# A change to a kernel

A Trainium2 kernel in raw Bass. Each change is traced through the code before it is run; then its result is given, and at the end why.

## The inputs

From the reference program:

~~~python
D_MODEL = 1024
BATCH = 1
SEQ = 256
DEPTH = 1
CONV_CH = D_MODEL // 2
CONV_K = 31
CONV_GROUPS = 8
POOL_CH = D_MODEL // 2
POOL_WINDOWS = (2, 4, 8, 16)
N_POOL_GROUPS = len(POOL_WINDOWS)
POOL_GROUP_CH = POOL_CH // N_POOL_GROUPS
POOL_GROUP_OUT = D_MODEL // N_POOL_GROUPS
N_BRANCH = 2
COL_A_VAL = CONV_CH
COL_A_GATE = 2 * CONV_CH
COL_POOL = 2 * CONV_CH + POOL_CH
COL_GATE_A = COL_POOL + D_MODEL
IN_COLS = COL_POOL + N_BRANCH * D_MODEL
D_FF = ((8 * D_MODEL // 3 + 127) // 128) * 128
FFN_K = 3
ALPHA = (2.0 * DEPTH) ** 0.25
BETA = (8.0 * DEPTH) ** -0.25
LN_EPS = 1e-5
N_MOD = 6
DEPTH_2 = 2
N_MIXERS = 3
GDN_DK = 128
GDN_DV = 128
GDN_HEADS = D_MODEL // GDN_DK
GDN_CONV = 4
GDN_CHUNK = 64
GDN_QK = GDN_HEADS * GDN_DK
GDN_V = GDN_HEADS * GDN_DV
GDN_IN = 2 * GDN_QK + 2 * GDN_V + 2 * GDN_HEADS
MOBA_DH = 128
MOBA_HEADS = D_MODEL // MOBA_DH
MOBA_BLOCK = 256
MOBA_TOPK = 3
MOBA_QBLOCK = 16
ROPE_THETA = 500000.0
ROPE_DIMS = MOBA_DH // 4
RET_DK = 256
def setup_inputs(seed=0):
    out = dict(first_inputs(seed))
    for name, value in second_inputs(seed + 1).items():
        if name != "x":
            out[name + "_2"] = value
    return out
def setup_inputs(seed=0):
    import zlib
    import numpy as np
    out = dict(_drawn_inputs(seed))
    spreads = {}
    factors = {'b_ada': 8.0,
     'b_dw_a': 8.0,
     'ln_a_g': 8.0,
     'ln_a_b': 49.013,
     'pool_scale': 8.0,
     'b_dw_f': 8.0,
     'a_norm_g_2': 22.712}
    for name, (base, spread) in spreads.items():
        noise = np.random.default_rng([zlib.crc32(name.encode()), seed]).standard_normal(out[name].shape)
        drawn = base * np.exp(spread * noise) if base else spread * noise
        out[name] = jnp.asarray(drawn.astype(out[name].dtype))
    for name, factor in factors.items():
        out[name] = (out[name] * factor).astype(out[name].dtype)
    return out
~~~

## The kernel

This version passes the check below. Parts that the changes do not touch are left out, as marked.

~~~python
from contextlib import ExitStack
import numpy as np
import concourse.bass as bass
from concourse import mybir
F = mybir.dt.float32
FR = mybir.dt.float32r
ALU = mybir.AluOpType
ACT = mybir.ActivationFunctionType
AX = mybir.AxisListType
P = 128
S = 256
D = 1024
# ... lines 13 to 108 left out
def delta_order(do):
# ... lines 110 to 141 left out
    for k in range(8):
# ... lines 143 to 148 left out
        elif k == 1:
            do["kback"](0)
        elif k == 2:
            do["kk"](0)
        elif k == 3:
            do["kback"](1)
# ... lines 155 to 171 stand in the diff
    tile(14, [step], [step, then("solve", 0)])
    tile(15, [step, then("state", 0)], [step])
    tile(16, [step, then("carry", 0)], [step, then("vturn", 1), then("vturn", 3)])
    tile(17, [step], [then("solve", 2)])
    tile(18, [], [then("solve", 1)])
    tile(19, [then("qk", 0)], [then("state", 1)])
    tile(20, [then("attnT", 0), then("carry", 1)], [then("qk", 1)])
    tile(21, [then("o", 0), then("solve", 3)], [then("attnT", 1)])
    tile(22, [then("o", 1)], [then("gate", 0, 1)])
    tile(23, [then("qk", 2)], [then("gturn", 0), then("gturn", 1), then("attnT", 2)])
    do["last"]()
    do["gout"](0)
    do["qk"](3)
    do["o"](2)
    do["gout"](1)
    do["attnT"](3)
# ... lines 188 to 197 left out
SHARED = {"first_norm": ("xbn", "xmv", "xrs", "xstat", "xn_v", "xT_v"), "first_act": ("silu_c", "xsd", "xn_a", "xT_a"),
# ... lines 199 to 201 left out
          "rule_pe": ("kturn_mm", "kback_mm", "kk", "lowT_mm", "turnT_mm", "P_mm", "T_mm", "TT_mm", "rv_mm", "vn_mm", "state_mm",
# ... lines 203 to 218 left out
    def up(self, name, key=0):
        chain = SEM_OF.get(name, name)
        n = self.count[chain] = self.count.get(chain, 0) + 1
        if self.counting:
            assert (name, key) not in self.place, (name, key)
            self.place[name, key] = n
        assert self.place[name, key] == n, (name, key)
        return self.sem(name), 1
    def at(self, name, key=0):
        return self.sem(name), 1 if self.counting else self.place[name, key]
# ... lines 229 to 233 left out
    def wait_ge(self, sem, value):
        if self.passed.get(sem.name, 0) < value:
            self.passed[sem.name] = value
            self.g.wait_ge(sem, value)
class Counting:
    def wait_ge(self, sem, value):
        return self
    def then_inc(self, sem, value):
        return self
# ... lines 243 to 246 left out
def program(nc, wts, head, vecs, csts, rows, xtok, xT, low_dram, inv_dram, out):
    with ExitStack() as ctx:
# ... lines 249 to 254 left out
        eps = sb("eps", [P, 24])
# ... lines 256 to 270 left out
        B = [sb(f"B{i}", [P, NC, S]) for i in range(6)]
        st = sb("st", [P, 2, S])
        ev = sb("ev", [P, 4, S])
        Z = sb("Z", [P, 24 * 256])
# ... lines 275 to 285 left out
        ident, b_ada, c_col = first[:, 0:P], first[:, P:P + 48], first[:, P + 48:P + 56]
        marks = Marks(sem)
        up, at = marks.up, marks.at
# ... lines 289 to 297 left out
        s_tm = [sem(f"s_tm{q}") for q in range(2)]
# ... lines 299 to 306 left out
        def quad(b):
            return bank[b][:, :].rearrange("p (i s) -> p i s", i=4)
# ... lines 309 to 323 left out
        qb, kb, vb = B[2], B[3], B[4]
        pba = bank[7][:, 0:32].rearrange("p (c n) -> p c n", c=2)
        beta, gg, gcol, nbeg, ex, ax, rl, egc, kdec = (smv(o) for o in (0, 16, 32, 48, 96, 112, 128, 144, 160))
        gr = Z[:, 0:2048].rearrange("p (c n s) -> p c n s", c=2, n=8)
# ... lines 328 to 330 left out
        kd = Z[:, 5120:6144].rearrange("p (g i s) -> p g i s", g=2, i=4)
        tm, tT, rv, vn = groups(B[0]), groups(B[1]), groups(h), groups(vb)
        ktm, og = tT, tT
        lm = crow[:, :].rearrange("p (c i s) -> p c i s", c=2, i=4)
# ... lines 335 to 340 stand in the diff
        def two(t, u):
            q, i = u // 2, u % 2 * 2
            return t.rearrange("p (c q) i s -> p c q i s", c=2)[:, :, q, i:i + 2, :]
        def turned_out(nid, k):
# ... lines 345 to 371 left out
        def sync(g, s):
# ... lines 373 to 375 left out
            for i in range(len(PLAN)):
# ... lines 377 to 392 left out
                if PLAN[i][0] == "gdn" and PLAN[i][1] in DELTA_AT:
                    what, q = DELTA_AT[PLAN[i][1]]
                    if what == "low":
                        s.wait_ge(*at("low", (0, q)))
                        s.wait_ge(*at("low", (1, q)))
                        for b in range(8):
                            d = slice(16 * b, 16 * b + 16)
# ... lines 400 to 402 left out
                        s.wait_ge(s_low[q], 128)
                        g.dma_start(blk_low[:, q, :], low_dram[q].rearrange("n b i j -> (n b) (i j)")).then_inc(s_blk[q], 16)
                    elif what == "inv":
                        s.wait_ge(*at("inv", (q, 15)))
# ... lines 407 to 418 stand in the diff
                    v = slice(512 * n, 512 * n + 512)
                    g.dma_start(out[c, :, v], ofin[:, c, v]).then_inc(s_out, 16)
            s.wait_ge(s_out, 64)
        def gpsimd(g, s):
            g.memset(idle[:, :].bitcast(F), 1.0).then_inc(*up("fill", "idle"))
            g.memset(ones[:, 0, :], 1.0 / 1024).then_inc(*up("fill", "1024"))
            g.memset(ones[:, 1, :], 1.0 / 512).then_inc(*up("fill", "512"))
            g.memset(ones[:, 2, :], 1.0).then_inc(*up("fill", "one"))
            g.memset(eps[:, 0:1], LN_EPS).then_inc(*up("fill", "eps"))
# ... lines 428 to 435 stand in the diff
                for _ in range(n):
                    g.matmul(bank[b][:, 0:S], idle[:, 0:P], idle[:, :], start=True, stop=True, skip_group_check=True)
            def three(o, wh, wl, xh, xl, first, last, flip=False):
                for n, (a, b) in enumerate(((wh, xh), (wh, xl), (wl, xh))):
                    l, r = (b, a) if flip else (a, b)
                    m = g.matmul(o, l, r, start=first and n == 0, stop=last and n == 2, skip_group_check=True)
# ... lines 442 to 547 left out
            for c in range(2):
# ... lines 549 to 552 left out
                m.then_inc(*up("turned", ("ya", c)))
# ... lines 554 to 569 left out
            def turn_out(nid):
                for half in range(2):
# ... lines 572 to 575 left out
                    m.then_inc(*up("turned", (nid, half)))
# ... lines 577 to 605 left out
            def turn_tok(nid, c, frees):
                for half in range(2):
# ... lines 608 to 612 left out
                    m.then_inc(*up("turned", (nid, c, half)))
# ... lines 614 to 681 left out
            def take_bank(*out_by):
                b, was = core_bank.take(out_by)
                s.wait_ge(*at(*was))
                return b
# ... lines 686 to 694 left out
            def z(k):
# ... lines 696 to 698 left out
                if k == 0:
                    s.wait_ge(*at("capped", (0, 1)))
# ... lines 701 to 705 left out
            def ba():
                for c in range(2):
                    for k in range(8):
                        s.wait_ge(*at("hl", ("x2", k)))
# ... lines 710 to 740 left out
            def kturn(q):
                for c in range(2):
                    b = take_bank("ktm", (c, q))
                    s.wait_ge(*at("ksilu", 4 * q + 3))
                    four_turned(b, lambda i: kb[:, 4 * q + i, c * P:c * P + P]).then_inc(*up("kturn_mm", (c, q)))
            def kback(q):
                for c in range(2):
                    b = take_bank("kback", (c, q))
                    s.wait_ge(*at("ktm", (c, q)))
                    four_turned(b, lambda i: ktm[:, 2 * c + q, i, :]).then_inc(*up("kback_mm", (c, q)))
            def kk(q):
                for c in range(2):
                    sl = slice(c * P, c * P + P)
                    b = take_bank("low", (c, q))
                    s.wait_ge(*at("kback", (c, q)))
                    four(b, lambda i: kb[:, 4 * q + i, sl], lambda i: kb[:, 4 * q + i, sl]).then_inc(*up("kk", (c, q)))
            def lowT(q):
                for c in range(2):
                    b = take_bank("lowT", (c, q))
                    s.wait_ge(*at("low", (c, q)))
# ... lines 761 to 771 stand in the diff
                pm_slot[r] = n_pm[0] % 2
                n_pm[0] += 1
                s.wait_ge(*at("lowT", (r // 2, r % 2)))
                s.wait_ge(*turned(lv - 1, r))
                four(b, lambda i: lt[:, r, i, :], lambda i: tm[:, r, i, :]).then_inc(*up("P_mm", (lv, r)))
            def level_t(lv, r):
                x = pm[:, pm_slot[r]]
                s.wait_ge(*(at("TT", (lv - 1, r)) if lv > 4 else at("turnT", (r // 2, r % 2))))
                if lv < 6:
                    b = take_bank("T", (lv, r))
                    s.wait_ge(*at("P", (lv, r)))
                    four(b, lambda i: tT[:, r, i, :], lambda i: x[:, i, :]).then_inc(*up("T_mm", (lv, r)))
                b = take_bank("TT", (lv, r))
                s.wait_ge(*at("P", (lv, r)))
                four(b, lambda i: x[:, i, :], lambda i: tT[:, r, i, :]).then_inc(*up("TT_mm", (lv, r)))
            def vturn(r):
# ... lines 788 to 791 left out
            def solve(r):
# ... lines 793 to 796 left out
            def state(q):
                b = take_bank("state", q)
# ... lines 799 to 801 left out
            def carry(q):
                b = take_bank("r1", q)
                s.wait_ge(*at("state", q))
                four(b, lambda i: kb[:, 4 * q + i, P:2 * P], lambda i: ss[:, q, i, :]).then_inc(*up("carry_mm", q))
            def qk(u):
# ... lines 807 to 812 left out
                m.then_inc(*up("qk", u))
            def attnT(u):
# ... lines 815 to 828 left out
            def o(u):
# ... lines 830 to 835 left out
                s.wait_ge(*at("attnT", u))
# ... lines 837 to 843 left out
            def gturn(u):
                b, x = take_bank("gl", u), two(og, u)
                s.wait_ge(*at("gated", u))
                for n in range(4):
                    m = g.transpose(bank[b][:, n * P:n * P + P], x[:, n % 2, n // 2, :], ident)
                m.then_inc(*up("gturn_mm", u))
            def residual_in():
# ... lines 851 to 853 left out
                for k in range(8):
                    carry_in("x2", k)
            def gout(k):
                for n, cs in [(k, (0, 1) if k < 5 else (0,))] + ([(5, (1,)), (6, (1,)), (7, (1,))] if k == 7 else []):
                    rows_out_of("gout", n, (fh if n < 4 else hh)[:, n, :], (fl if n < 4 else hl)[:, n, :], at("gl", n // 2), cs,
                                n == 7)
# ... lines 860 to 867 stand in the diff
            def qk_tile(n):
                if n > 3:
                    free = at(*ATT_FREE["tile", n])
                else:
# ... lines 872 to 883 left out
            def turned(hd):
# ... lines 885 to 887 left out
                g.transpose(bank[b][:, 0:P], p0[:, hd, :], ident)
                g.transpose(bank[b][:, P:2 * P], pr[:, hd, 0:P], ident)
                g.transpose(bank[b][:, 2 * P:3 * P], pr[:, hd, P:2 * P], ident).then_inc(*up("probT_mm", hd))
# ... lines 891 to 941 left out
        def scalar(g, s):
            def high(j):
                if j < len(UNITS):
# ... lines 945 to 947 left out
                    g.activation(hi[:, j % SPLIT, :], raw[:, PLACE[j] % RAW, :], ACT.Copy).then_inc(*up("hi", j))
            n_table = [0]
            def table(f):
                s.wait_ge(*at("fill", "one"))
                g.activation(dummy[:, n_table[0]:n_table[0] + 1], ones[:, 2, 0:1], f)
                n_table[0] += 1
            def scale_x(k):
                g.activation(xs[:, k, :], xa[:, k, :], ACT.Copy, scale=ALPHA1).then_inc(*up("xs", (n_xs[0], k)))
# ... lines 956 to 961 left out
            s.wait_ge(*at("fill", "eps2"))
            for c in range(2):
                s.wait_ge(*at("xmv", c))
                g.activation(xrs[:, c:c + 1], xmv[:, 2 * c + 1:2 * c + 2], ACT.Sqrt, bias=eps[:, 0:1]).then_inc(*up("xsd", c))
            s.wait_ge(*at("xstat"))
            g.activation(xt[:, 0, :], xt[:, 0, :], ACT.Identity, scale=xrs[:, 0:1], bias=xnm).then_inc(*up("xn_a"))
            for b in (0, 2):
                s.wait_ge(*at("xT_mm", b))
                g.activation(xh[:, 2 * b:2 * b + 2, :].rearrange("p a b -> p (a b)"), bank[4 + b][:, :],
                             ACT.Copy).then_inc(*up("xT_a", b))
# ... lines 972 to 983 left out
            def diagonals(n):
                for _ in range(TAPS_AT[n]):
                    i = PE_TAPS[tap_n[0]]
                    tap_n[0] += 1
                    for t in range(4):
# ... lines 989 to 993 left out
                        g.activation(d, ident, ACT.Copy, scale=V("w_dw_a", t * 31 + i)).then_inc(*up("diag", (i, t)))
# ... lines 995 to 1000 left out
            for t in range(4):
                s.wait_ge(*at("acc", ("inb", t // 2)))
                g.activation(up_pad[:, t, 16:272], acc(4, t), ACT.Copy).then_inc(*up("pool_in", t))
# ... lines 1004 to 1014 left out
            for n in range(8):
                if n == 2:
                    high(UNIT["pool", 0] + AHEAD)
                    diagonals(6)
                    for i in range(8):
                        s.wait_ge(*(at("unit", UNIT["pool", 0]) if i == 7 else at("yb_mm", i)))
                        g.activation(yb[:, i, :], bank[6 + i % 2][:, 0:S], ACT.Copy,
                                     scale=V("pool_scale", i)).then_inc(*up("yb", i))
# ... lines 1023 to 1051 left out
            for n in range(8):
                s.wait_ge(*at("merged", n))
                g.activation(hh[:, n, :], mg[:, n, :], ACT.Copy).then_inc(*up("merged_hi", n))
# ... lines 1055 to 1059 left out
            def normed(nid):
                for c in range(2):
                    s.wait_ge(*at("tmv", (nid, c)))
                g.activation(frs, fmv[:, :, 1:2], ACT.Sqrt, bias=eps[:, 0:1]).then_inc(*up("tsd", nid))
# ... lines 1064 to 1067 left out
            def affine(nid, k, gain, bias, o):
                s.wait_ge(*at("turned", (nid, k // 4)))
                g.activation(o[:, k, :], turned_out(nid, k), ACT.Identity, scale=gain(k), bias=bias(k)).then_inc(*up("n_a", (nid, k)))
            def turned_high(nid, gain, bias, o):
                def high_part(k):
                    s.wait_ge(*at("n_v" if k in H2_V else "n_a", (nid, k)))
                    g.activation(hh[:, k, :], o[:, k, :], ACT.Copy).then_inc(*up("hh", (nid, k)))
# ... lines 1075 to 1090 left out
            def ffn(kup, kdown, conv):
                for j in range(FF):
                    for half in (0, 1):
# ... lines 1094 to 1105 left out
                        else:
                            g.activation(e, p, ACT.Copy if half else ACT.Silu).then_inc(*up("ff_out", (kup, t)))
# ... lines 1108 to 1110 left out
                    g.activation(fh[:, j % 4, :], ev[:, (2 * j) % 4, :], ACT.Copy).then_inc(*up("f_hi", (kup, j)))
# ... lines 1112 to 1118 left out
            def norm_tokens(nid, gain, bias, j):
                def deviation(c):
                    s.wait_ge(*at("tmv", (nid, c)))
                    g.activation(frs[:, c, :], fmv[:, c, 1:2], ACT.Sqrt, bias=eps[:, 0:1]).then_inc(*up("tsd", (nid, c)))
# ... lines 1123 to 1126 left out
                def affine(c):
                    s.wait_ge(*at("turned", (nid, c, 1)))
# ... lines 1129 to 1132 left out
                def high_part(c, p):
                    a, b = PARTS[p]
                    s.wait_ge(*at("n_v" if a < 4 else "n_a", (nid, b - 1, c)))
                    g.activation(hh[:, a:b, c * P:c * P + P], xa[:, a:b, c * P:c * P + P], ACT.Copy).then_inc(*up("hh", (nid, p, c)))
# ... lines 1137 to 1152 left out
            def ffn_tokens(kup, kdown, kr):
# ... lines 1154 to 1158 left out
                for j in range(4, FF):
                    for half in (0, 1):
                        t, n = 2 * j + half, j + half * FF
                        high(UNIT[kup, n] + AHEAD)
                        if t == 8:
                            for c in range(2):
                                s.wait_ge(*at("f4_mm", (kup, c)))
                                g.activation(fh[:, :, c * P:c * P + P], quad(6 + c), ACT.Copy).then_inc(*up("f4_hi", (kup, c)))
# ... lines 1167 to 1173 left out
                    g.activation(fh[:, j % 4, :], ev[:, (2 * j) % 4, :], ACT.Copy).then_inc(*up("f_hi", (kup, j)))
# ... lines 1175 to 1179 left out
            normed("x2")
            turned_high("x2", veccol("ln2_g"), veccol("ln2_b"), xa)
            core_bank = Ring({})
            def take_bank():
                return core_bank.take(None)[0]
# ... lines 1185 to 1191 left out
            def soft(i):
                if i == 0:
# ... lines 1194 to 1196 left out
                    g.activation(sm[:, 80:88], V("a_log", 0, 8), ACT.Exp).then_inc(*up("softe", 1))
                    s.wait_ge(*at("soft", 2))
                    g.activation(ex, ex, ACT.Exp).then_inc(*up("softe", 0))
# ... lines 1200 to 1205 left out
                    rows_bank[q] = take_bank()
            def decays():
                s.wait_ge(*at("gcum"))
# ... lines 1209 to 1221 stand in the diff
                g.activation(dst, dst, ACT.Silu).then_inc(*up(("ksilu", "vsilu", "qsilu")[n // 8], n % 8))
            def gdn_tile(n, half):
                t = DELTA_TILES[n]
# ... lines 1225 to 1227 left out
                if n > 4 and n != 8:
                    silu(n - 1)
                s.wait_ge(*at("unit", UNIT["gdn", t]))
                g.activation((kb, vb, qb)[n // 8][:, n % 8, :], bank[tile_bank(n)][:, 0:S], ACT.Copy,
                             scale=V("a_conv", t * 4 + 3)).then_inc(*up("conv4_0", n))
                if n == 4:
                    for i in range(4):
                        silu(i)
            def kturn(q):
                for c in range(2):
                    b = take_bank()
                    s.wait_ge(*at("kturn_mm", (c, q)))
                    g.activation(rv[:, 2 * c + q], quad(b), ACT.Square).then_inc(*up("ksq", (c, q)))
                if q == 0:
                    silu(7)
# ... lines 1243 to 1259 stand in the diff
            def lowT(q):
                for c in range(2):
                    b = take_bank()
                    s.wait_ge(*at("lowT_mm", (c, q)))
                    g.activation(lt[:, 2 * c + q], quad(b), ACT.Copy).then_inc(*up("lowT", (c, q)))
            def turnT(q):
                for c in range(2):
                    b = take_bank()
                    s.wait_ge(*at("turnT_mm", (c, q)))
                    g.activation(tT[:, 2 * c + q], quad(b), ACT.Copy).then_inc(*up("turnT", (c, q)))
            def level_p(lv, r):
                take_bank()
            def level_t(lv, r):
                take_bank()
                if lv < 6:
                    take_bank()
            def vturn(r):
# ... lines 1277 to 1279 left out
                for i in range(4):
                    hd = 4 * q + i
                    g.activation(rv[:, r, i, :], bank[b][:, i * P:i * P + P], ACT.Copy,
                                 scale=beta[:, c, hd:hd + 1]).then_inc(*up("rv", (r, i) if i < 3 else r))
            def one_bank(*a):
                take_bank()
            def state(q):
                b = take_bank()
                s.wait_ge(*at("state_mm", q))
                g.activation(ss[:, q], quad(b), ACT.Copy).then_inc(*up("state", q))
            def qk(u):
# ... lines 1291 to 1297 left out
            def attnT(u):
                b = take_bank()
                s.wait_ge(*at("attnT_mm", u))
                g.activation(two(aT, u), by_two(b), ACT.Copy).then_inc(*up("attnT", u))
# ... lines 1302 to 1306 left out
            def gate(*us):
                for u in us:
                    s.wait_ge(*at("o_mm", u))
                    g.activation(two(tm, u), by_two(o_bank[u]), ACT.Square).then_inc(*up("osq", u))
# ... lines 1311 to 1313 left out
            def gturn(u):
# ... lines 1315 to 1319 left out
                g.activation(x[:, 2 * u:2 * u + 2, :].rearrange("p a b -> p (a b)"), bank[b][:, :], ACT.Copy,
                             scale=V("a_norm_g")).then_inc(*up("gh", u))
            def gout(k):
                if k < 6:
                    high(UNIT["gout", k] + AHEAD)
# ... lines 1325 to 1332 stand in the diff
            ffn_tokens("w130", "w20", "w13r0")
            table(ACT.Sqrt)
            norm_tokens("x4", veccol("ln2_g_2", 0), veccol("ln2_b_2", 0), UNIT["vt", 2])
            for k in range(4):
                high(UNIT["vt", k] + AHEAD)
            def exps(hd):
                x = stat[:, hd, :]
                s.wait_ge(*at("sneg", hd))
                g.activation(p0[:, hd, :], p0[:, hd, :], ACT.Exp, bias=x[:, 0:1], scale=128.0 ** -0.5,
                             accum_out=x[:, 2:3]).then_inc(*up("exp", (hd, 0)))
                g.activation(pr[:, hd, :], pr[:, hd, :], ACT.Exp, bias=x[:, 1:2], scale=128.0 ** -0.5,
                             accum_out=x[:, 3:4]).then_inc(*up("exp", (hd, 1)))
            def turned(hd):
# ... lines 1346 to 1351 left out
                g.activation(pT3[:, hd % 4, :], bank[b][:, 0:3 * P], ACT.Copy).then_inc(*up("probT", hd))
            def apply(hd):
# ... lines 1354 to 1357 left out
                g.activation(hh[:, hd, :], bank[b][:, 0:S], ACT.Copy).then_inc(*up("att_hi", hd))
            for n in range(16):
# ... lines 1360 to 1362 left out
                g.activation(dst, bank[ATT_BANK["tile", n]][:, 0:S], ACT.Copy).then_inc(*up("qk_out", n))
# ... lines 1364 to 1381 left out
            for b in (0, 1):
                g.activation(vv[:, 0, b * 512:b * 512 + 512], bank[b][:, :], ACT.Copy).then_inc(*up("v_a", b))
# ... lines 1384 to 1396 left out
            for c in range(2):
                s.wait_ge(*at("fmv", c))
                g.activation(frs[:, c, :], fmv[:, c, 1:2], ACT.Sqrt, bias=eps[:, 0:1]).then_inc(*up("fsd", c))
# ... lines 1400 to 1402 left out
        def vector(g, s):
            def ada(i):
# ... lines 1405 to 1412 left out
                if n < 16 or n % 8 == 7:
# ... lines 1414 to 1416 left out
                    g.scalar_tensor_tensor(out=m, in0=m, scalar=1.0 if name[:2] == "sc" else 0.0,
                                           in1=b_ada[:, a:col + 1], op0=ALU.add, op1=ALU.add).then_inc(*up("mod", key))
# ... lines 1419 to 1426 left out
            def residual_gated(nid, b0, kind, gate, name, n_xs):
                s.wait_ge(*at("mod", name))
                for n in range(8):
                    s.wait_ge(*at("xs", (n_xs, n)))
                    s.wait_ge(*(at("unit", UNIT[kind]) if n > 5 else at("acc", (kind[0], n // 2))))
                    g.scalar_tensor_tensor(out=xa[:, n, :], in0=acc(b0, n), scalar=gate(n), in1=xs[:, n, :], op0=ALU.mult,
                                           op1=ALU.add).then_inc(*up("res", (nid, n)))
# ... lines 1434 to 1467 left out
            s.wait_ge(*at("fill", "pad"))
# ... lines 1469 to 1475 left out
            def tap(i):
                for t in range(4):
                    w, src = V("w_dw_a", t * 31 + i), ypad[:, t, 2 + i:2 + i + S]
                    if i == 0:
                        s.wait_ge(*at("ya", t))
                        g.tensor_scalar(cv[:, t, :], src, w, V("b_dw_a", t), ALU.mult, ALU.add).then_inc(*up("tap", (i, t)))
                    else:
                        s.wait_ge(*at("tap", (i - 1, t)))
                        g.scalar_tensor_tensor(out=cv[:, t, :], in0=src, scalar=w, in1=cv[:, t, :], op0=ALU.mult,
                                               op1=ALU.add).then_inc(*up("tap", (i, t)))
            def window(lev):
# ... lines 1487 to 1489 left out
                else:
                    s.wait_ge(*at("fill", "pool"))
# ... lines 1492 to 1563 left out
            for n in range(8):
# ... lines 1565 to 1568 left out
                g.tensor_tensor(mg[:, n, :], mg[:, n, :], yb[:, n, :], ALU.add).then_inc(*up("merged", n))
# ... lines 1570 to 1592 left out
            def turned_affine(nid, k, gain, bias, o):
                s.wait_ge(*at("turned", (nid, k // 4)))
                g.tensor_scalar(o[:, k, :], turned_out(nid, k), gain(k), bias(k), ALU.mult, ALU.add).then_inc(*up("n_v", (nid, k)))
# ... lines 1596 to 1617 left out
            def ffn(kup, kdown, conv):
                for j in range(FF):
                    for half in (0, 1):
# ... lines 1621 to 1623 left out
                        if conv:
                            s.wait_ge(*at("tap2", t))
                            g.scalar_tensor_tensor(out=e[:, 1:], in0=p[:, 0:S - 1], scalar=V("w_dw_f", n * 3 + 1),
                                                   in1=e[:, 1:], op0=ALU.mult, op1=ALU.add).then_inc(*up("tap1", t))
                            s.wait_ge(*at("tap1", t))
                            g.scalar_tensor_tensor(out=e[:, 2:], in0=p[:, 0:S - 2], scalar=V("w_dw_f", n * 3),
                                                   in1=e[:, 2:], op0=ALU.mult, op1=ALU.add).then_inc(*up("ff_conv", (kup, t)))
# ... lines 1631 to 1642 left out
            def norm_tokens(nid, kind, gain, bias, j):
# ... lines 1644 to 1657 left out
                def affine(c, k):
                    s.wait_ge(*at("turned", (nid, c, 0)))
                    g.tensor_scalar(xa[:, k, c * P:c * P + P], bank[4 + 2 * c][:, k * P:k * P + P], gain(k), bias(k), ALU.mult,
                                    ALU.add).then_inc(*up("n_v", (nid, k, c)))
# ... lines 1662 to 1691 left out
            def ffn_tokens(kup, kdown, kr):
# ... lines 1693 to 1698 left out
                for j in range(4, FF):
                    for half in (0, 1):
                        t, n = 2 * j + half, j + half * FF
                        low(UNIT[kup, n] + AHEAD)
                        if t == 8:
                            for c in range(2):
                                s.wait_ge(*at("f4_hi", (kup, c)))
                                v = slice(c * P, c * P + P)
                                g.tensor_tensor(fl[:, :, v], quad(6 + c), fh[:, :, v].bitcast(F),
# ... lines 1708 to 1717 left out
            residual_gated("x2", 0, ("down", FF - 1), modcol("g2"), "g2", 1)
            normed("x2")
            turned_parts("x2", veccol("ln2_g"), veccol("ln2_b"), xa)
            low(UNIT["down", FF - 1] + AHEAD)
            core_bank = Ring({})
            def take_bank():
                return core_bank.take(None)[0]
            def z(k):
# ... lines 1726 to 1731 stand in the diff
                    s.wait_ge(*at("soft", 0))
                    g.tensor_scalar(rl, ax, 0.0, None, ALU.max).then_inc(*up("soft", 1))
                    s.wait_ge(*at("soft", 1))
                    g.scalar_tensor_tensor(out=ex, in0=rl, scalar=-2.0, in1=ax, op0=ALU.mult,
                                           op1=ALU.add).then_inc(*up("soft", 2))
                else:
                    s.wait_ge(*at("softe", 2))
                    g.tensor_tensor(ex, ex, rl, ALU.add).then_inc(*up("soft", 3))
# ... lines 1740 to 1747 left out
            def rows(c, q):
                b = take_bank() if c else 2 + q
                s.wait_ge(*at("rows", (c, q)))
                if c == 0:
                    s.wait_ge(*at("gcum"))
                    g.tensor_tensor(kdec[:, 0, 4 * q:4 * q + 4], quad(b)[:, :, P - 1], gcol[:, 0, 4 * q:4 * q + 4],
                                    ALU.subtract).then_inc(*up("last_gate", q))
                for i in range(4):
                    hd = 4 * q + i
                    s.wait_ge(*at("gcum"))
                    m = g.scalar_tensor_tensor(out=gr[:, c, hd, :], in0=bank[b][:, i * P:i * P + P],
                                               scalar=gcol[:, c, hd:hd + 1], in1=C("ncaus"), op0=ALU.subtract, op1=ALU.max)
                m.then_inc(*up("capped", (c, q)))
# ... lines 1761 to 1778 left out
            def kturn(q):
                banks = [take_bank(), take_bank()]
                for c in range(2):
                    s.wait_ge(*at("ksq", (c, q)))
                    g.tensor_reduce(kss[:, c, 4 * q:4 * q + 4], rv[:, 2 * c + q], AX.X, ALU.add).then_inc(*up("kss", (c, q)))
# ... lines 1784 to 1791 left out
            def kback(q):
                take_bank()
                take_bank()
            def kk(q):
                for c in range(2):
                    b = take_bank()
                    s.wait_ge(*at("kk", (c, q)))
                    s.wait_ge(*at("decay", (c, q)))
# ... lines 1800 to 1808 left out
            def lowT(q):
                take_bank()
                take_bank()
            def inv(q, j0, j1):
                a, x = bm[q]
                if j0 == 0:
                    g.tensor_copy(x, C("eye16")[0:64, :].rearrange("p (i j) -> p i j", i=16)).then_inc(*up("inv", (q, 0)))
                    s.wait_ge(s_blk[q], 16)
                for j in range(j0, j1):
                    n = 15 - j
                    v = ev[0:64, 2, 0:n * (j + 1)].rearrange("p (i j) -> p i j", i=n)
                    s.wait_ge(*at("inv", (q, j)))
                    g.tensor_tensor(v, a[:, j + 1:16, j:j + 1].to_broadcast([64, n, j + 1]),
                                    x[:, j:j + 1, 0:j + 1].to_broadcast([64, n, j + 1]), ALU.mult).then_inc(*up("inv", (q, j, "v")))
                    s.wait_ge(*at("inv", (q, j, "v")))
                    g.tensor_tensor(x[:, j + 1:16, 0:j + 1], x[:, j + 1:16, 0:j + 1], v,
                                    ALU.subtract).then_inc(*up("inv", (q, j + 1)))
            def turnT(q):
# ... lines 1827 to 1829 left out
            def level_p(lv, r):
# ... lines 1831 to 1835 left out
                s.wait_ge(*at("P_mm", (lv, r)))
                g.tensor_tensor(pm[:, k], quad(b), C("lev", (lv - 4) * P, (lv - 3) * P).unsqueeze(1).to_broadcast([P, 4, P]),
                                ALU.mult).then_inc(*up("P", (lv, r)))
                pm_done[k] = at("TT_mm", (lv, r))
            def level_t(lv, r):
# ... lines 1841 to 1847 stand in the diff
                s.wait_ge(*(at("TT", (lv - 1, r)) if lv > 4 else at("turnT", (r // 2, r % 2))))
                g.tensor_tensor(v, v, blocks(quad(b), lv, 1), ALU.subtract).then_inc(*up("TT", (lv, r)))
            def one_bank(*a):
                take_bank()
            def solve(r):
# ... lines 1853 to 1855 left out
                g.tensor_copy(vn[:, r], quad(b)).then_inc(*up("vn", r))
            def carry(q):
# ... lines 1858 to 1861 left out
                for i in range(4):
                    hd = 4 * q + i
                    m = g.scalar_tensor_tensor(out=rv[:, 2 + q, i, :], in0=bank[b][:, i * P:i * P + P],
                                               scalar=nbeg[:, 1, hd:hd + 1], in1=rv[:, 2 + q, i, :], op0=ALU.mult,
                                               op1=ALU.add)
                m.then_inc(*up("r1", q))
            def qk(u):
                b, hs = take_bank(), slice(2 * u, 2 * u + 2)
                s.wait_ge(*at("qk", u))
                g.tensor_tensor(two(aT, u), by_two(b), gr[:, :, hs, :], ALU.mult).then_inc(*up("attn", u))
# ... lines 1872 to 1875 left out
            def attnT(u):
# ... lines 1877 to 1879 left out
                g.tensor_scalar(qss[:, :, hs], bank[b][:, 0:4].rearrange("p (c n) -> p c n", c=2), P * NORM_EPS,
                                P * NORM_EPS * NORM_EPS, ALU.mult, ALU.add).then_inc(*up("qss", u))
# ... lines 1882 to 1884 left out
            def gate(*us):
                for u in us:
                    hs = slice(2 * u, 2 * u + 2)
                    s.wait_ge(*at("osq", u))
                    g.tensor_reduce(mo[:, :, hs], two(tm, u), AX.X, ALU.add).then_inc(*up("oss", u))
                    s.wait_ge(*at("oss", u))
                    s.wait_ge(*at("qss", u))
                    g.scalar_tensor_tensor(out=mo[:, :, hs], in0=mo[:, :, hs], scalar=1.0 / P, in1=qss[:, :, hs],
                                           op0=ALU.mult, op1=ALU.add).then_inc(*up("orms", u))
                hs = slice(2 * us[0], 2 * us[-1] + 2)
# ... lines 1895 to 1905 left out
            def gturn(u):
                xh, xl = ((fh, fl), (hh, hl))[u // 2]
                b, v = take_bank(), slice(2 * u, 2 * u + 2)
# ... lines 1909 to 1911 left out
                                       op0=ALU.mult, op1=ALU.subtract).then_inc(*up("gl", u))
            def gout(k):
                if k < 6:
                    low(UNIT["gout", k] + AHEAD)
# ... lines 1916 to 1922 stand in the diff
            ffn_tokens("w130", "w20", "w13r0")
            norm_tokens("x4", ("w20", FF - 1), veccol("ln2_g_2", 0), veccol("ln2_b_2", 0), UNIT["vt", 2])
            for k in range(4):
                low(UNIT["vt", k] + AHEAD)
            def rope(dst, n):
# ... lines 1928 to 1935 left out
                g.tensor_tensor(x, x, y, ALU.add).then_inc(*up("roped", i))
            def scores(hd):
                b, x = ATT_BANK["s", hd], stat[:, hd, :]
                s.wait_ge(*at("scores", hd))
                g.tensor_tensor_reduce(p0[:, hd, :], bank[b][:, 0:P], C("caus"), 1.0, -3e38, ALU.add, ALU.max,
                                       x[:, 0:1]).then_inc(*up("smax", (hd, 0)))
                g.tensor_tensor_reduce(pr[:, hd, :], bank[b][:, P:3 * P], C("caus0", 0, 256), 1.0, -3e38, ALU.add,
# ... lines 1943 to 1995 left out
            for c in range(2):
# ... lines 1997 to 2010 left out
                g.scalar_tensor_tensor(out=v, in0=v, scalar=frs[:, c, :], in1=row_gb[:, 1, 0:512], op0=ALU.mult,
                                       op1=ALU.add).then_inc(*up("out_tok", (c, 0)))
# ... lines 2013 to 2016 left out
                g.tensor_tensor(v, v, row_gb[:, 1, 512:1024], ALU.add).then_inc(*up("out_tok", (c, 1)))
# ... lines 2018 to 2121 left out
~~~

## The check

Each version is built for the chip and then run in the instruction-level simulator with its race detector on. The run must end, and the outputs must be finite and agree with the reference within bounds. A version can fail by a data race, a semaphore race, a deadlock, NaN or inf, wrong values, a read of memory that it has not written, or a refusal by the build. The simulator fills memory that was never written with NaN and refuses most reads of bytes that still belong to an earlier tile.

## Change 1, to the kernel above

~~~diff
--- before.py
+++ after.py
@@ -155,17 +155,20 @@
             do["lowT"](0)
         elif k == 4:
             do["kk"](1)
+            do["inv"](0, 0, 8)
         elif k == 5:
             do["lowT"](1)
+            do["inv"](0, 8, 15)
         elif k == 6:
-            do["inv"](0, 0, 15)
+            do["inv"](1, 0, 8)
+    do["inv"](1, 8, 15)
     tile(8)
-    do["inv"](1, 0, 6)
     tile(9)
-    do["inv"](1, 6, 15)
+    do["fill"](0)
     tile(10)
     do["turnT"](0)
     tile(11, [step], [step])
+    do["fill"](1)
     tile(12, [step], [step])
     do["turnT"](1)
     tile(13, [step], [step, then("vturn", 0), then("vturn", 2)])
@@ -335,6 +338,8 @@
         qsq = crow[:, :].rearrange("p (u i s) -> p u i s", u=2, i=2)
         kss, krn, qss, mo, ocf = (smv(o) for o in (176, 192, 208, 224, 240))
         blk_low = ev[0:64, 0:2, :]
+        tm_blk = [st[:, q, 0:P].rearrange("p (n j) -> p n j", n=8) for q in range(2)]
+        blk_of = eps[:, 8:16]
         bm = [[x[:, q, :].rearrange("p (i j) -> p i j", i=16) for x in (blk_low, blk)] for q in range(2)]
         def blocks(v, lv, side):
             return v.rearrange("p i (b h m) -> p i b h m", h=2, m=1 << lv)[:, :, :, side, :]
@@ -407,12 +412,7 @@
                         g.dma_start(inv_dram[q].rearrange("n b i j -> (n b) (i j)"), blk[:, q, :]).then_inc(s_inv[q], 16)
                     else:
                         s.wait_ge(s_inv[q], 16)
-                        s.wait_ge(*at("fill", "tm"))
-                        for c in range(2):
-                            for b in range(8):
-                                d = slice(16 * b, 16 * b + 16)
-                                g.dma_start(tm[d, 2 * c + q, :, d],
-                                            inv_dram[q, 4 * c:4 * c + 4, b].rearrange("n i j -> i n j")).then_inc(s_tm[q], 16)
+                        g.dma_start(tm_blk[q], inv_dram[q].rearrange("n b i j -> (b i) n j")).then_inc(s_tm[q], 16)
             for c in range(2):
                 for n in range(2):
                     s.wait_ge(*at("out_tok", (c, n)))
@@ -428,8 +428,6 @@
             g.memset(eps[:, 1:2], NORM_EPS).then_inc(*up("fill", "eps2"))
             g.memset(ypad[:, :, 0:32], 0.0).then_inc(*up("fill", "pad"))
             g.memset(up_pad[:, :, 0:16], 0.0).then_inc(*up("fill", "pool"))
-            s.wait_ge(*at("turned", ("x2", 1)))
-            g.memset(tm[:, :, :, :], 0.0).then_inc(*up("fill", "tm"))
         def tensor(g, s):
             def spin(n, b=7):
                 s.wait_ge(*at("fill", "pad"))
@@ -761,11 +759,11 @@
                     four_turned(b, lambda i: lm[:, c, i, :]).then_inc(*up("lowT_mm", (c, q)))
             pm_slot, n_pm = {}, [0]
             def turned(lv, r):
-                return at("T", (lv, r)) if lv > 3 else (s_tm[r % 2], 256)
+                return at("T", (lv, r)) if lv > 3 else at("tm", (r % 2, 7))
             def turnT(q):
                 for c in range(2):
                     b = take_bank("turnT", (c, q))
-                    s.wait_ge(s_tm[q], 256)
+                    s.wait_ge(*at("tm", (q, 7)))
                     four_turned(b, lambda i: tm[:, 2 * c + q, i, :]).then_inc(*up("turnT_mm", (c, q)))
             def level_p(lv, r):
                 b = take_bank("P", (lv, r))
@@ -860,8 +858,8 @@
             def nothing(*a):
                 pass
             delta_order({"z": z, "ba": ba, "soft": nothing, "gsum": gsum, "rows": rows, "decays": nothing, "tile": gdn_tile, "kturn": kturn,
-                         "kback": kback, "kk": kk, "lowT": lowT, "inv": nothing, "turnT": turnT, "level_p": level_p, "level_t": level_t, "vturn": vturn,
-                         "solve": solve, "state": state, "carry": carry, "last": residual_in, "qk": qk, "attnT": attnT, "o": o,
+                         "kback": kback, "kk": kk, "lowT": lowT, "inv": nothing, "fill": nothing, "turnT": turnT, "level_p": level_p, "level_t": level_t,
+                         "vturn": vturn, "solve": solve, "state": state, "carry": carry, "last": residual_in, "qk": qk, "attnT": attnT, "o": o,
                          "gate": nothing, "gturn": gturn, "gout": gout})
             ffn_tokens("w130", "w20", "w13r0", "x3", [[at(*core_bank.out[4 + 2 * c + half]) for half in range(2)] for c in range(2)])
             absorb("vt", "x4", [[at("ff_out", ("w130", 2 * FF - 4 + 2 * c + half)) for half in range(2)] for c in range(2)])
@@ -1209,13 +1207,17 @@
                 g.activation(egc, gcol, ACT.Exp).then_inc(*up("egc"))
                 s.wait_ge(*at("last_gate", 1))
                 g.activation(kdec[:, 0, :], kdec[:, 0, :], ACT.Exp).then_inc(*up("kdec"))
+                decay(0)
                 for q in range(2):
-                    for c in range(2):
-                        v = gr[:, c, 4 * q:4 * q + 4, :]
-                        s.wait_ge(*at("capped", (c, q)))
-                        g.activation(v, v, ACT.Exp, scale=-1.0).then_inc(*up("decay", (c, q)))
+                    s.wait_ge(*at("capped", (1, q)))
                     g.activation(qdec[:, 4 * q:4 * q + 4, :].rearrange("p a b -> p (a b)"), bank[rows_bank[q]][:, :],
                                  ACT.Exp).then_inc(*up("rows_out", (1, q)))
+                keys_back(0)
+            def decay(q):
+                for c in range(2):
+                    v = gr[:, c, 4 * q:4 * q + 4, :]
+                    s.wait_ge(*at("capped", (c, q)))
+                    g.activation(v, v, ACT.Exp, scale=-1.0).then_inc(*up("decay", (c, q)))
             def silu(n):
                 dst = (kb, vb, qb)[n // 8][:, n % 8, :]
                 s.wait_ge(*at("conv4", n))
@@ -1243,17 +1245,28 @@
                 v = kss[:, :, 4 * q:4 * q + 4]
                 s.wait_ge(*at("kss", (1, q)))
                 g.activation(krn[:, :, 4 * q:4 * q + 4], v, ACT.Sqrt, bias=eps[:, 1:2]).then_inc(*up("ksd", q))
+            def keys_back(q):
+                for c in range(2):
+                    b = take_bank()
+                    s.wait_ge(*at("kback_mm", (c, q)))
+                    g.activation(kb[:, 4 * q:4 * q + 4, c * P:c * P + P], quad(b), ACT.Copy).then_inc(*up("kback", (c, q)))
             def kback(q):
+                if q:
+                    keys_back(1)
+                else:
+                    decay(1)
                 s.wait_ge(*at("kdec"))
                 s.wait_ge(*at("ktm", (0, q)))
                 for i in range(4):
                     hd = 4 * q + i
                     g.activation(kd[:, q, i, :], ktm[:, q, i, :], ACT.Copy,
                                  scale=kdec[:, 0, hd:hd + 1]).then_inc(*up("kd", (q, i) if i < 3 else q))
-                for c in range(2):
-                    b = take_bank()
-                    s.wait_ge(*at("kback_mm", (c, q)))
-                    g.activation(kb[:, 4 * q:4 * q + 4, c * P:c * P + P], quad(b), ACT.Copy).then_inc(*up("kback", (c, q)))
+            def fill(q):
+                s.wait_ge(s_tm[q], 16)
+                s.wait_ge(*at("block_of"))
+                for b in range(8):
+                    g.activation(tm[:, q::2, :, 16 * b:16 * b + 16], tm_blk[q].rearrange("p (c n) j -> p c n j", c=2), ACT.Copy,
+                                 scale=blk_of[:, b:b + 1]).then_inc(*up("tm", (q, b)))
             def kk(q):
                 take_bank()
                 take_bank()
@@ -1325,8 +1338,8 @@
             def nothing(*a):
                 pass
             delta_order({"z": z, "ba": nothing, "soft": soft, "gsum": nothing, "rows": rows, "decays": decays, "tile": gdn_tile, "kturn": kturn,
-                         "kback": kback, "kk": kk, "lowT": lowT, "inv": nothing, "turnT": turnT, "level_p": level_p, "level_t": level_t, "vturn": vturn,
-                         "solve": one_bank, "state": state, "carry": one_bank, "last": lambda: silu(23), "qk": qk,
+                         "kback": kback, "kk": kk, "lowT": lowT, "inv": nothing, "fill": fill, "turnT": turnT, "level_p": level_p, "level_t": level_t,
+                         "vturn": vturn, "solve": one_bank, "state": state, "carry": one_bank, "last": lambda: silu(23), "qk": qk,
                          "attnT": attnT, "o": o, "gate": gate, "gturn": gturn, "gout": gout})
             table(ACT.Sqrt)
             norm_tokens("x3", veccol("ln1_g_2", 0), veccol("ln1_b_2", 0), UNIT["w13r0", 2])
@@ -1726,6 +1739,7 @@
                 low(UNIT["gz", k] + AHEAD)
             def soft(i):
                 if i == 0:
+                    g.tensor_reduce(blk_of, ident.rearrange("p (b j) -> p b j", b=8), AX.X, ALU.add).then_inc(*up("block_of"))
                     s.wait_ge(*at("beta"))
                     g.tensor_tensor(ax, pba[:, :, 8:16], V("dt", 0, 8).unsqueeze(1).to_broadcast([P, 2, 8]),
                                     ALU.add).then_inc(*up("soft", 0))
@@ -1841,7 +1855,7 @@
                 if lv < 6:
                     b, v = take_bank(), blocks(tm[:, r], lv, 0)
                     s.wait_ge(*at("T_mm", (lv, r)))
-                    s.wait_ge(*(at("T", (lv - 1, r)) if lv > 4 else (s_tm[r % 2], 256)))
+                    s.wait_ge(*(at("T", (lv - 1, r)) if lv > 4 else at("tm", (r % 2, 7))))
                     g.tensor_tensor(v, v, blocks(quad(b), lv, 0), ALU.subtract).then_inc(*up("T", (lv, r)))
                 b, v = take_bank(), blocks(tT[:, r], lv, 1)
                 s.wait_ge(*at("TT_mm", (lv, r)))
@@ -1916,7 +1930,7 @@
             def nothing(*a):
                 pass
             delta_order({"z": z, "ba": nothing, "soft": soft, "gsum": gsum, "rows": rows, "decays": decays, "tile": gdn_tile, "kturn": kturn,
-                         "kback": kback, "kk": kk, "lowT": lowT, "inv": inv, "turnT": turnT, "level_p": level_p, "level_t": level_t, "vturn": one_bank,
+                         "kback": kback, "kk": kk, "lowT": lowT, "inv": inv, "fill": nothing, "turnT": turnT, "level_p": level_p, "level_t": level_t, "vturn": one_bank,
                          "solve": solve, "state": one_bank, "carry": carry, "last": nothing, "qk": qk, "attnT": attnT, "o": o,
                          "gate": gate, "gturn": gturn, "gout": gout})
             norm_tokens("x3", ("gout", 7), veccol("ln1_g_2", 0), veccol("ln1_b_2", 0), UNIT["w13r0", 2])
~~~

### Trace

**Step 1. Hunks in diff order.**
- `delta_order`: `inv(0)` becomes (0,0,8) at k=4 and (0,8,15) at k=5. `inv(1)` becomes (1,0,8) at k=6 and (1,8,15) before `tile(8)`. `fill(0)` follows `tile(9)`, and `fill(1)` follows `tile(11)`.
- Views: `tm_blk[q] = st[:, q, 0:P]` as [128,8,16], and `blk_of = eps[:, 8:16]`.
- SP: sixteen DMAs into `tm` (256 increments) become one DMA into `tm_blk[q]` (16).
- GpSimd: the `tm` memset and its wait on `turned ("x2",1)` go.
- PE: `turned` and `turnT` wait on `at("tm", (q,7))`, and the dictionary gains `fill`.
- ACT: `decay(q)` is taken out of `decays` and `keys_back(q)` out of `kback`, `kback` is reordered, and `fill` is new.
- DVE: a `block_of` reduce is added, and `level_t` has a new wait.

**Step 2. Contents of `tm`.** `inv_dram[q]` has axes n=8, b=8, i=16, j=16, with strides 2048, 256, 16 and 1. In "(b i) n j", b and i merge, since 256 = 16·16. Partition 16b+i therefore receives row i of block b for all eight n. Here n = 4c+head, matching the old source slice `4*c:4*c+4`.

`fill(q)` writes `tm[:, q::2, :, 16*b:16*b+16]`, shape [128,2,4,16], from `tm_blk[q]` split as c=2, n=4. For q=1 the groups are 1 and 3, which is 2c+q. For b=0 columns 0..15 are written, for b=4 columns 64..79, and for b=7 columns 112..127, on all 128 partitions. Both fills together cover all four groups, so the removed zeroing leaves no unwritten bytes.

Off-diagonal values are the data times `blk_of[p,b]`. `blk_of` reduces `ident` over 16 columns: partition 37 gets 1 only at b=2. Zero times finite data is zero, so this equals the old matrix.

**Step 3. Operand rules.** The fill has three free dimensions, SBUF in and out, and a [P,1] scale, the form already used for `kd`. The Trainium skill's page "ScalarE: Activation LUTs" allows per-partition pointer operands for the scale. The reduce has input [128,8,16] and output [128,8], which fits the eight columns 8..15. `eps` is 24 wide. Other users of `eps` and `st` are partly left out, so their overlap cannot be excluded from sight. The printed `eps` uses are columns 0 and 1.

**Step 4. Does the fill read its operands too early?** It opens with `s.wait_ge(s_tm[q], 16)` and `s.wait_ge(*at("block_of"))`. One DMA now posts exactly 16, the full count, which "DMA: Bandwidth & Descriptors" in the Trainium skill makes the landing condition. The DMA itself follows `s_inv[q] >= 16`, hence the completed store of `inv_dram[q]`. Its two slots in `st` are separate for q=0 and q=1. Closed for the printed accesses.

**Step 5. Readers of `tm`.** Eight increments per q run on the `tm` chain, so key (q,7) is placed at 8 or 16 if that chain carries only fills. If it is shared, `Marks` counts the same calls anyway. `turnT`, `level_p` at level 4 and `level_t` at level 4 all wait for that key; later levels wait for `T`. No remaining wait asks `s_tm` for 256.

**Step 6. Waits that left with the memset.** The old memset waited for `turned ("x2",1)` before overwriting B[0]. ACT waits for `turned (nid, k // 4)` in `affine` for x2, and much later PE work precedes `fill`. Is the old content of B[0] still being read? The x2 transposes are behind those waits, so that reader is closed. `fill("tm")` was waited for only by the removed SP line.

**Step 7. `decays` against `kback`, ACT.** ACT now calls `take_bank` for kback(0) inside `decays`. Could its ring position differ from PE's? `kback(0)` waits on `kdec`, which ACT itself produces in `decays`, so `decays` must come first. A take between the two calls would shift banks. The lines around k=0 are left out. `z` uses its own bank path in what is printed, and `kback(1)` still takes two at k=3, as PE does.

**Step 8. A cycle through `keys_back(0)`?** ACT waits for `kback_mm (0,0)` and (1,0). PE needs `ktm (c,0)`, from DVE after `ksd`, which ACT's `kturn(0)` gives. If `decays` follows both `kturn` calls, nothing in that chain needs a later ACT instruction, except possibly z(1). Its high parts are split `AHEAD` units early, and, the `lo` mark of its weights apart, z(0) waits only for `capped (0,1)`, a DVE mark. The bank of z(1) is not shown. DVE's `kk(0)` needs `decay (c,0)`, issued before `keys_back(0)`. `kk(1)` needs `decay (c,1)`, issued by ACT at k=1, ahead of k=4. No cycle is visible.

**Step 9. `rows_out`.** It now waits for `capped (1,q)`. That mark follows DVE's read of the same c=1 bank, so ACT and DVE do not meet in it. For `decay(q)`, each v still waits for its own `capped (c,q)`. kd(0) still waits for `kdec` and `ktm (0,0)`; it does not read the `kb` that `keys_back` overwrites. The overwrite follows `kback_mm`, which follows `ktm` and so the `kturn_mm` reads.

**Step 10. Inverse split.** For q=0, j=0 copies eye16, waits for `s_blk[0]` and uses n=15, 15 elements. j=7 uses n=8, 64 elements. The second call starts at j=8, n=7, 63 elements, waiting for `inv (0,8)`, incremented by j=7. The last, j=14, uses 15 elements and increments `inv (0,15)`. q=1 is the same and starts after q=0 ends, so the shared temporary `ev[0:64, 2]` is not interleaved.

**Step 11. Can the earlier waits starve SP?** DVE now needs `s_blk[0]` at k=4 instead of k=6, and `s_blk[1]` at k=6 instead of after `tile(8)`. `low (1,0)` exists from k=2 and `low (1,1)` from k=4, so data precedes the waits. SP reaches those DMAs at gdn plan entries, behind weight slots that splits release. The slack is about two units less; `DELTA_AT`, `RAW` and `AHEAD` values are left out. `fill(0)` after tile 9 likewise moves the first wait on `s_tm[0]` one tile earlier, and inv(0) is then long finished. `fill(1)` precedes `turnT(1)`; the tile 11 steps would need only q=0 groups if their order follows the turnT order.

**Step 12. Weighing.** No printed line yields a certain fault. The largest remaining risk is a hang, from SP's plan position or from the unseen place of `decays`; next is a race on `st` or `eps[:, 8:16]`. The riskiest new access is the masked write of `tm`, closed by `s.wait_ge(s_tm[q], 16)` before it and `at("tm", (q, 7))` after it. The expectation is that the version passes.

Verdict before the run: it passes the check (chance of passing: 80 in 100).

### Result

The version passed the check. It also gave the right result on a Trainium2 chip.

## Why change 1 passed

A near version deadlocked:

~~~text
DeadlockException: Deadlock detected!
simulate(): machine quiescent with 53 timeline(s) still parked — deadlock:
  core 0 I-12470: parked on SemWait { wait: SyncWait { sync_type: semaphore, id: 125, ant_name: Some("s_tm0"), wait_mode: sem_ge_imm, wait_value: Some(256), wait_reg: None }, receive_overhead_ns: 7 }
  core 0 I-13589: parked on SemWait { wait: SyncWait { sync_type: semaphore, id: 96, ant_name: Some("barrier_Pool_Activation_PE_DVE_SP_gather"), wait_mode: sem_ge_imm, wait_value: Some(4), wait_reg: None }, receive_overhead_ns: 8 }
[cut]
~~~

From that version to this one:

~~~diff
--- before.py
+++ after.py
@@ -1856,5 +1856,5 @@
                     b, v = take_bank(), blocks(tm[:, r], lv, 0)
                     s.wait_ge(*at("T_mm", (lv, r)))
-                    s.wait_ge(*(at("T", (lv - 1, r)) if lv > 4 else (s_tm[r % 2], 256)))
+                    s.wait_ge(*(at("T", (lv - 1, r)) if lv > 4 else at("tm", (r % 2, 7))))
                     g.tensor_tensor(v, v, blocks(quad(b), lv, 0), ALU.subtract).then_inc(*up("T", (lv, r)))
                 b, v = take_bank(), blocks(tT[:, r], lv, 1)
~~~

The change cuts what each `s_tm[q]` can reach. Before, 2 × 8 = 16 DMAs of `then_inc(s_tm[q], 16)` gave 256. Now one DMA into `tm_blk[q]` gives 16, and ACT's `fill` builds `tm`, with its last write marked `tm (q, 7)`. Every wait for the old 256 therefore had to move.

The place most easily missed is DVE's `level_t`, at level 4: `else at("tm", (r % 2, 7))`. The near version differs in that line alone. It still had `(s_tm[r % 2], 256)`, and its message shows `s_tm0` parked on `sem_ge_imm` 256. That value cannot be reached when one completion adds 16. The other printed wait, on the barrier semaphore, is likely a consequence; the message does not name the pair.

In the passing version, PE's `turned` and `turnT` and DVE's `level_t` all wait for `tm (q, 7)`, while ACT's `fill` waits for `s_tm[q]` at 16, the full count of its single DMA. The deciding rule, that a wait's value must not exceed the sum of the increments, comes from the code's counts and the message. The Trainium skill's "DMA: Bandwidth & Descriptors" supports 16 as the completion count of one DMA.

The trace in hindsight. Step 5 decided it: it listed `turnT`, `level_p` and `level_t` at level 4 and found that no remaining wait asks `s_tm` for 256. Step 4 supplies the other half, the single DMA's 16. The recounted numbers hold, among them the inverse sizes 15, 64, 63 and 15. Step 8 says `z(0)` "waits only for `capped (0,1)`"; lines of `z` are left out, so that rested on unseen text. Steps 3, 7 and 11 also leaned on left-out lines: other users of `st` and `eps`, the place of `decays`, and `DELTA_AT`. The pass settles those doubts for the simulated schedule: no hang, race or bank mismatch was found. The chip run gave the right result. No printed false value was found.

To carry over. When several DMAs on one semaphore are replaced by fewer, recount the total it can reach and check every wait on it on every engine, including waits inside conditional expressions such as `if lv > 4 else`.
